# A change to a kernel

A Trainium2 kernel in raw Bass for eight cores. Each change is traced through the code before it is run; then its result is given, and at the end why.

## The inputs

From the reference program:

~~~python
D_MODEL = 1024
BATCH = 8
SEQ = 4096
DEPTH = 1
HEAD_DIM = 64
A_HEADS = D_MODEL // (2 * HEAD_DIM)
A_KV_HEADS = max(1, A_HEADS // 4)
A_WINDOW = 128
B_HEADS = D_MODEL // (2 * HEAD_DIM)
B_PATTERNS = ((128, 1), (512, 4), (2048, 16))
BLOCK = 128
ROPE_THETA = 10000.0
EPS = 1e-6
NEG = -1e30
A_WIDTH = A_HEADS * HEAD_DIM
A_KV_WIDTH = A_KV_HEADS * HEAD_DIM
B_WIDTH = B_HEADS * HEAD_DIM
MIX_WIDTH = A_WIDTH + B_WIDTH
IN_SPLITS = (A_WIDTH, A_KV_WIDTH, A_KV_WIDTH, A_WIDTH, B_WIDTH, B_WIDTH, B_WIDTH, B_WIDTH)
IN_WIDTH = sum(IN_SPLITS)
def setup_inputs(seed: int = 0) -> dict:
    key = jax.random.key(seed)
    ks = jax.random.split(key, 10)
    f32 = jnp.float32
    x = jax.random.normal(ks[0], (BATCH, SEQ, D_MODEL), f32)
    norm_gain = 1.0 + 0.1 * jax.random.normal(ks[1], (DEPTH, D_MODEL), f32)
    w_in = jax.random.normal(ks[2], (DEPTH, D_MODEL, IN_WIDTH), f32) * D_MODEL ** -0.5
    q_norm_a = 1.0 + 0.1 * jax.random.normal(ks[3], (DEPTH, HEAD_DIM), f32)
    k_norm_a = 1.0 + 0.1 * jax.random.normal(ks[4], (DEPTH, HEAD_DIM), f32)
    sinks_a = 0.5 * jax.random.normal(ks[5], (DEPTH, A_HEADS), f32)
    q_norm_b = 1.0 + 0.1 * jax.random.normal(ks[6], (DEPTH, HEAD_DIM), f32)
    k_norm_b = 1.0 + 0.1 * jax.random.normal(ks[7], (DEPTH, HEAD_DIM), f32)
    w_out = jax.random.normal(ks[8], (DEPTH, MIX_WIDTH, D_MODEL), f32) * MIX_WIDTH ** -0.5
    return {"x": x, "norm_gain": norm_gain, "w_in": w_in,
            "q_norm_a": q_norm_a, "k_norm_a": k_norm_a, "sinks_a": sinks_a,
            "q_norm_b": q_norm_b, "k_norm_b": k_norm_b, "w_out": w_out}
~~~

## The kernel

This version passes the check below. Parts that the changes do not touch are left out, as marked.

~~~python
import math
import numpy as np
import ml_dtypes
import concourse.bass as bass
import concourse.mybir as mybir
from collections import namedtuple
from contextlib import ExitStack
from concourse.bass_utils import run_bass_kernel_spmd
F32 = mybir.dt.float32
BF16 = mybir.dt.bfloat16
AF = mybir.ActivationFunctionType
ALU = mybir.AluOpType
S = 4096
D = 1024
E_IN = 3328
NCORES = 8
EPS = 1e-6
TB = 512
NTB = S // TB
NR, NA, NJJ = 4, 4, 32
C_QA, C_KA, C_VA, C_GA, C_QB, C_KB, C_VB, C_GB = 0, 512, 640, 768, 1280, 1792, 2304, 2816
QA, QB, KB = ([(_c + 128 * _i, _g, _k, _t + _i) for _i in range(4)]
              for _c, _g, _k, _t in ((C_QA, 0, "q", 0), (C_QB, 2, "q", 4), (C_KB, 3, "k", 1)))
QK = [(C_KA, 1, "k", 0), QA[0], QA[1], KB[0], QA[2], QA[3], KB[1], QB[0], QB[1], KB[2], QB[2], KB[3], QB[3]]
NQK = len(QK)
# ... lines 26 to 30 left out
def make_groups():
    groups = []
    add = lambda n, kind, *which: groups.extend((n, kind, i) for i in which)
    add(0, "qk", 0, 1, 2)
    add(1, "turn", 0, 1, 2, 3)
    add(1, "qk", 0, 1, 2)
    for pair in ((3, 6), (4, 5)):
        for n in range(2):
            add(n, "qk", *pair)
    for n in range(2):
        add(n, "gate", 0, 1)
    add(0, "qk", 7, 8)
    add(1, "qk", 7, 8)
    for n in range(2):
        add(n, "gate", 2, 3)
    for i in range(2):
        add(i, "va", 0)
        add(0, "vb", 2 * i)
        add(0, "qk", 9 + i)
        add(0, "vb", 2 * i + 1)
        add(1, "qk", 9 + i)
    for n in range(2):
        add(n, "gate", 4, 5)
    for i in range(2):
        add(1, "vb", 2 * i)
        add(0, "qk", 11 + i)
        add(1, "vb", 2 * i + 1)
        add(1, "qk", 11 + i)
    for n in range(2):
        add(n, "gate", 6, 7)
    for n in range(2, NTB):
        for i in range(NQK):
            add(n, "qk", i)
# ... lines 64 to 70 left out
GROUPS = make_groups()
NG = len(GROUPS)
of_kind = lambda kind: [(_n, _i) for _n, _kind, _i in GROUPS if _kind == kind]
CHUNKS, VTILES, GATES = of_kind("qk"), of_kind("vb"), of_kind("gate")
CHAIN, VTILE, GATED = ({_x: _k for _k, _x in enumerate(_list)} for _list in (CHUNKS, VTILES, GATES))
TURNED = {_i: _g for _g, (_n, _kind, _i) in enumerate(GROUPS) if _kind == "turn"}
GEND = [1 + max(_g for _g in range(NG) if GROUPS[_g][0] == _n) for _n in range(NTB)]
FIRST_CHUNK = [0, 0] + [_n * NQK for _n in range(2, NTB)]
LAST_GATES = [(0, 6)] + [(_n, 4) for _n in range(2, NTB)]
LAST_CHUNKS = [2 * NQK - 1] + [(_n + 1) * NQK - 1 for _n in range(2, NTB)]
def chunks_beside(lag, all_gates):
    beside, left = [], []
    for n, kind, i in GROUPS:
        now = []
        if kind == "qk":
            left.append(CHAIN[n, i])
            now = left[:-lag]
        elif kind == "gate" and (all_gates or (n, i) in LAST_GATES):
            now = left
        left = left[len(now):]
        beside.append(now)
    return beside
def build_nc():
    nc = bass.Bass("TRN2", target_bir_lowering=False)
    dt = lambda name, shape, dtype, kind: nc.dram_tensor(name, shape, dtype, kind=kind).ap()
    x = dt("x", [S, D], F32, "ExternalInput")
    w_in = dt("w_in", [D, E_IN], F32, "ExternalInput")
    w_out = dt("w_out", [D, D], F32, "ExternalInput")
    gain_b = dt("gain_b", [128, D], F32, "ExternalInput")
    gvec = dt("gvec", [128, 4], F32, "ExternalInput")
    sinks_rep = dt("sinks_rep", [128, 4], F32, "ExternalInput")
    cosT = dt("cosT", [128, S], F32, "ExternalInput")
# ... lines 103 to 109 stand in the diff
    KTs = dt("KTs", [5, 128, S], BF16, "Internal")
    GTs = dt("GTs", [8, 128, S], BF16, "Internal")
    VAs = dt("VAs", [S, 128], BF16, "Internal")
    VBs = dt("VBs", [S, 4, 128], BF16, "Internal")
    MTs = dt("MTs", [8, 128, S // 2], BF16, "Internal")
    with ExitStack() as ctx:
        sem = lambda n: ctx.enter_context(nc.semaphore(n))
        sems = lambda n, k: [sem(f"{n}{i}") for i in range(k)]
        sb = lambda n, s, d: ctx.enter_context(nc.sbuf_tensor(n, s, d))
        early = dict(Qc0=sb("Qc0", [128, S // NWIN], BF16), Kc0=sb("Kc0", [128, S], BF16),
                     Gc0=sb("Gc0", [128, S // NWIN], BF16), V1_0=sb("V1_0", [128, 17, 128], BF16),
                     mask_a=sb("mask_a", [128, 2, 512], BF16), ones_sb=sb("ones_sb", [128, 64], BF16),
                     sinkb=sb("sinkb", [128, 4], F32))
        with ExitStack() as c1:
            PB = projection_buffers(nc, c1)
        AB = attention_buffers(nc, ctx, early)
        OB = output_buffers(nc, ctx)
# ... lines 127 to 133 stand in the diff
        def tensor(e):
            P["tensor"](e)
            A["tensor"](e)
            O["tensor"](e)
        def scalar(e):
            P["scalar"](e)
            A["scalar"](e)
            O["scalar"](e)
        def vector(e):
            P["vector"](e)
            A["vector"](e)
            O["vector"](e)
        def gpsimd(e):
            P["gpsimd"](e)
            A["gpsimd"](e)
        def sync(e):
            P["sync"](e, lambda: A["sync"](e, True))
            A["sync"](e, False)
            O["sync"](e)
        with nc.Block() as block:
            block.tensor(tensor)
            block.scalar(scalar)
            block.vector(vector)
# ... lines 157 to 179 stand in the diff
        kp16=[sb(f"kp16_{i}", [128, TB], BF16) for i in range(NKP)],
# ... lines 181 to 200 stand in the diff
    s_tr, s_x0, s_x1v, s_x1s = sem("s_tr"), sem("s_x0"), sem("s_x1v"), sem("s_x1s")
    is_q = lambda k: QK[CHUNKS[k][1]][2] == "q"
    position = lambda n, i: CHAIN[n, i] - FIRST_CHUNK[n]
    qs_of_slot = lambda k: sum(is_q(x) for x in range(k % NSO, k + 1, NSO))
    ks_upto = lambda k: sum(not is_q(x) for x in range(k + 1))
    def wait_o16_free(e, k):
        if k >= NSO:
            if is_q(k - NSO):
                e.wait_ge(d_o16[k % NSO], 16 * qs_of_slot(k - NSO))
            else:
                e.wait_ge(s_kp, ks_upto(k - NSO))
    def wait_pj_free(e, g):
        if g < NPJ:
            return
        n, kind, i = GROUPS[g - NPJ]
        if kind == "qk":
            e.wait_ge(s_ta, CHAIN[n, i] + 1)
        elif kind == "vb":
            e.wait_ge(s_vb, VTILE[n, i] + 1)
        elif kind == "va":
            e.wait_ge(s_va, n + 1)
        elif kind == "turn":
# ... lines 223 to 228 stand in the diff
        if n == 0:
            e.wait_ge(s_x0, 4)
        elif n == 1:
            e.wait_ge(s_x1v, 2)
            e.wait_ge(s_x1s, 2)
        else:
            wait_turned(e, n)
    def wait_turned(e, n):
        e.wait_ge(d_xsT[n % NXB], 64 * len(range(n, 1, -NXB)))
    def load_x_tile(e, k):
        xv = T["x"].rearrange("(n j a r) d -> n r a j d", j=NJJ, a=NA, r=NR)
        for a in range(NA):
            e.dma_start(out=xt[k % NXT][32 * a:32 * a + 32, :], in_=xv[k // 4][k % 4][a]).then_inc(d_xt[k % NXT], 16)
    def stored(e, n):
        for s in range(NSO):
            e.wait_ge(d_o16[s], 16 * sum(is_q(k) for k in range(s, n * NQK, NSO)))
        for s in range(NKP):
            e.wait_ge(d_kp[s], 16 * len(range(s, ks_upto(n * NQK - 1), NKP)))
        for s in range(NSG):
            e.wait_ge(d_g16[s], 16 * len(range(s, n * 8, NSG)))
        for s in range(NVS):
            e.wait_ge(d_vst[s], 16 * len(range(s, n * 4, NVS)))
        for s in range(2):
            e.wait_ge(d_vast[s], 16 * len(range(s, n, 2)))
    def tensor(e):
        def project_fm(n, g, col):
            wait_pj_free(e, g)
            wait_xsT(e, n)
            if n == 0:
                e.wait_ge(d_w[wblock(col)], 16)
            for dc in range(8):
# ... lines 260 to 274 stand in the diff
                e.wait_ge(d_w[wblock(C_VB)], 16)
                e.wait_ge(d_w[wblock(C_VB + 256)], 16)
            for dc in range(8):
                i = e.matmul(pj(g)[:], lhsT=xsT[n % NXB][:, dc, j * 128:(j + 1) * 128], rhs=w16[:, dc, C_VB:C_VB + 512],
                             start=(dc == 0), stop=(dc == 7))
            i.then_inc(s_pj, 1)
        def project_va(n, g):
            wait_pj_free(e, g)
            for j in range(4):
                for dc in range(8):
                    i = e.matmul(pj(g)[:, 128 * j:128 * j + 128], lhsT=xsT[n % NXB][:, dc, j * 128:(j + 1) * 128],
                                 rhs=w16[:, dc, C_VA:C_VA + 128], start=(dc == 0), stop=(dc == 7))
            i.then_inc(s_pj, 1)
        def turn_x(g, j):
            wait_pj_free(e, g)
            e.wait_ge(s_xs16, 4 + j + 1)
            for c in range(8):
                i = e.transpose(out=tr_ps[g % NPJ][:, c, :], in_=xs16[j][:, c * 128:(c + 1) * 128], identity=ident_sb[:])
            i.then_inc(s_pj, 1)
        e.wait_ge(d_ident, 16)
        for j in range(4):
            e.wait_ge(s_xs16, j + 1)
            for c in range(8):
                i = e.transpose(out=tr_ps[j][:, c, :], in_=xs16[j][:, c * 128:(c + 1) * 128], identity=ident_sb[:])
            i.then_inc(s_tr, 1)
        for g, (n, kind, i) in enumerate(GROUPS):
            if kind == "qk":
                project_fm(n, g, QK[i][0])
            elif kind == "vb":
                project_vb(n, g, i)
            elif kind == "va":
                project_va(n, g)
            elif kind == "turn":
                turn_x(g, i)
# ... lines 309 to 315 stand in the diff
            if k >= 1:
                e.wait_ge(s_ss, k)
            e.activation(out=junk16[:], in_=xt[k % NXT][:], func=AF.Square, accum_out=ss[:, k:k + 1]).then_inc(s_ss, 1)
        def rms(k0, k1):
            e.wait_ge(s_ss, k1)
            e.activation(out=rstd[:, k0:k1], in_=ss[:, k0:k1], func=AF.Ln, scale=1.0 / D, bias=EPS).then_inc(s_ln, k1 - k0)
            e.wait_ge(s_ln, k1)
            e.activation(out=rstd[:, k0:k1], in_=rstd[:, k0:k1], func=AF.Exp, scale=-0.5).then_inc(s_rs, k1 - k0)
        def square_and_copy(n, g, i):
            k = CHAIN[n, i]
# ... lines 326 to 337 stand in the diff
        def inverse_norm(k):
            cs = k % NCH
            e.wait_ge(s_ms, k + 1)
            if k >= NCH:
                e.wait_ge(s_o16, k - NCH + 1)
            e.activation(out=rinv[cs][:], in_=ms_ps[k % 2][:], func=AF.Ln, bias=EPS).then_inc(s_lnv, 1)
            e.wait_ge(s_lnv, k + 1)
            e.activation(out=rinv[cs][:], in_=rinv[cs][:], func=AF.Exp, scale=-0.5,
                         bias=(-math.log(8.0) if is_q(k) else 0.0)).then_inc(s_rinv, 1)
        def gate(g, x):
            s = x % NSG
            e.wait_ge(s_pj, g + 1)
            if x >= NSG:
                e.wait_ge(d_g16[s], 16 * (x // NSG))
            e.activation(out=g16[s][:], in_=pj(g)[:], func=AF.Silu).then_inc(s_g16, 1)
        def store_gate(x):
            n, gi = GATES[x]
            e.wait_ge(s_g16, x + 1)
            e.dma_start(out=T["GTs"][gi][:, n * TB:(n + 1) * TB], in_=g16[x % NSG][:]).then_inc(d_g16[x % NSG], 16)
        def keep_turned(j):
            e.wait_ge(s_tr, j + 1)
            e.activation(out=xsT[0][:, :, j * 128:(j + 1) * 128], in_=tr_ps[j][:], func=AF.Copy).then_inc(s_x0, 1)
        def keep_second(g, j):
            e.wait_ge(s_pj, g + 1)
            e.activation(out=xsT[1][:, :, j * 128:(j + 1) * 128], in_=tr_ps[g % NPJ][:], func=AF.Copy).then_inc(s_x1s, 1)
        e.dma_start(out=ident_sb[:], in_=T["ident"]).then_inc(d_ident, 16)
        e.dma_start(out=gainb[:], in_=T["gain_b"]).then_inc(d_gain, 16)
# ... lines 365 to 371 left out
        beside = chunks_beside(2, True)
        for g, (n, kind, i) in enumerate(GROUPS):
            if kind == "qk" and i == 0 and 1 < n < NTB - 1:
                rms(4 * (n + 1), 4 * (n + 2))
            for k in beside[g]:
                inverse_norm(k)
            if kind == "qk":
# ... lines 379 to 389 left out
            elif kind == "gate":
# ... lines 391 to 396 left out
                elif 1 < n < NTB - 2 and i >= 4:
                    squares(4 * (n + 2) + i - 4)
        store_gate(len(GATES) - 1)
    def vector(e):
        def scale_x(k):
            e.wait_ge(s_rs, k + 1)
            if k >= 4:
                if k < 8:
                    e.wait_ge(s_tr, k - 3)
                elif k < 12:
                    e.wait_ge(s_pj, TURNED[k - 8] + 1)
# ... lines 408 to 411 left out
            e.scalar_tensor_tensor(out=xs16[k % 4][:], in0=xt[k % NXT][:], scalar=rstd[:, k:k + 1], in1=gainb[:],
                                   op0=ALU.mult, op1=ALU.mult).then_inc(s_xs16, 1)
        def rotate_cos(n, g, i):
            k = CHAIN[n, i]
            cs, gc = k % NCH, QK[i][1]
            e.wait_ge(s_qc, k + 1)
            if i == 0:
                e.wait_ge(d_cs[n % 2], 32 * (n // 2 + 1))
            if k >= NCH:
                e.wait_ge(s_tc, k - NCH + 1)
            e.scalar_tensor_tensor(out=ta[cs][:], in0=pj(g)[:], scalar=gv[:, gc:gc + 1], in1=cosb[n % 2][:],
# ... lines 423 to 432 stand in the diff
            if k >= NCH:
                e.wait_ge(s_o16, k - NCH + 1)
            e.tensor_tensor(out=tc[k % NCH][:], in0=ta[k % NCH][:], in1=tb[k % NCH][:], op=ALU.add).then_inc(s_tc, 1)
        def normalise(k):
# ... lines 437 to 439 left out
            e.tensor_tensor(out=o16[k % NSO][:], in0=tc[k % NCH][:], in1=rinv[k % NCH][:],
                            op=ALU.mult).then_inc(s_o16, 1)
        def copy_vb(n, g, j):
            k = VTILE[n, j]
            e.wait_ge(s_pj, g + 1)
            if k >= NVS:
                e.wait_ge(d_vst[k % NVS], 16 * (k // NVS))
            e.tensor_copy(out=vst[k % NVS][:], in_=pj(g)[:].rearrange("p (m e) -> p m e", m=4)).then_inc(s_vb, 1)
        def copy_va(n, g):
            e.wait_ge(s_pj, g + 1)
            if n >= 2:
                e.wait_ge(d_vast[n % 2], 16 * (n // 2))
            e.tensor_copy(out=vast[n % 2][:], in_=pj(g)[:].rearrange("p (j e) -> p j e", j=4)).then_inc(s_va, 1)
        def keep_turned(j):
            e.wait_ge(s_tr, j + 1)
            e.tensor_copy(out=xsT[0][:, :, j * 128:(j + 1) * 128], in_=tr_ps[j][:]).then_inc(s_x0, 1)
        def keep_second(g, j):
            e.wait_ge(s_pj, g + 1)
            e.tensor_copy(out=xsT[1][:, :, j * 128:(j + 1) * 128], in_=tr_ps[g % NPJ][:]).then_inc(s_x1v, 1)
        scale_x(0)
        scale_x(1)
        keep_turned(0)
# ... lines 462 to 468 stand in the diff
            elif kind == "va":
                copy_va(n, g)
            elif kind == "turn":
# ... lines 472 to 481 stand in the diff
                normalise(k)
            if kind == "qk":
                p = position(n, i)
                if n < 2 and 20 <= p < 24:
                    scale_x(8 + p - 20)
                elif 1 < n < NTB - 1 and i in (1, 3, 5, 7):
# ... lines 488 to 493 stand in the diff
            if x >= NKP:
                e.wait_ge(d_kp[x % NKP], 16 * (x // NKP))
            e.tensor_copy(out=kp16[x % NKP][:].rearrange("p (j a r) -> p r a j", a=NA, r=NR),
                          in_=o16[k % NSO][:].rearrange("p (r a j) -> p r a j", a=NA, r=NR)).then_inc(s_kp, 1)
        for b, c in enumerate(WCOLS):
            if b < 2:
                e.wait_ge(d_xt[b], 64)
            elif b == 2:
                e.wait_ge(d_xt[1], 128)
# ... lines 503 to 510 stand in the diff
        vav = T["VAs"].rearrange("(n j a r) e -> n a j r e", j=NJJ, a=NA, r=NR)
        def load_x(k):
            if k >= NXT:
                e.wait_ge(s_xs16, k - NXT + 1)
            load_x_tile(e, k)
        def load_tables(n):
            if n >= 2:
                e.wait_ge(s_tb, CHAIN[n - 2, NQK - 1] + 1)
            e.dma_start(out=cosb[n % 2][:], in_=T["cosT"][:, n * TB:(n + 1) * TB]).then_inc(d_cs[n % 2], 16)
            e.dma_start(out=sinb[n % 2][:], in_=T["sinT"][:, n * TB:(n + 1) * TB]).then_inc(d_cs[n % 2], 16)
        def store_qk(k):
            n, i = CHUNKS[k]
            cols = slice(n * TB, (n + 1) * TB)
            if is_q(k):
                e.wait_ge(s_o16, k + 1)
                e.dma_start(out=T["QTs"][QK[i][3]][:, cols], in_=o16[k % NSO][:]).then_inc(d_o16[k % NSO], 16)
            else:
                x = ks_upto(k) - 1
                e.wait_ge(s_kp, x + 1)
                e.dma_start(out=T["KTs"][QK[i][3]][:, cols], in_=kp16[x % NKP][:]).then_inc(d_kp[x % NKP], 16)
        def store_vb(n, j):
            k = VTILE[n, j]
            e.wait_ge(s_vb, k + 1)
            e.dma_start(out=vbv[n][j], in_=vst[k % NVS][:]).then_inc(d_vst[k % NVS], 16)
        def store_va(n):
            e.wait_ge(s_va, n + 1)
            e.dma_start(out=vav[n], in_=vast[n % 2][:]).then_inc(d_vast[n % 2], 16)
        def turn_x(k):
            n, j = k // 4, k % 4
            e.wait_ge(s_xs16, k + 1)
            if n >= NXB and j == 0:
                e.wait_ge(s_pj, GEND[n - NXB])
# ... lines 543 to 556 stand in the diff
            for k in beside[g]:
                store_qk(k)
            if kind == "qk":
                p = position(n, i)
                if n < 2 and 12 <= p < 16:
# ... lines 562 to 567 left out
                if 1 < n < NTB - 1 and i in (3, 5, 7, 9):
                    turn_x(4 * (n + 1) + (i - 3) // 2)
                    if n + 2 < NTB:
                        load_x(4 * (n + 2) + (i - 3) // 2)
            elif kind == "vb":
                store_vb(n, i)
            elif kind == "va":
                store_va(n)
# ... lines 576 to 582 stand in the diff
NWIN, NU = 2, 16
Job = namedtuple("Job", "u w c dil n r half mask col0 group first last")
Group = namedtuple("Group", "u w c kind n r last fin")
def make_jobs():
    jobs, groups = [], []
    for u in range(NU):
# ... lines 589 to 599 left out
        for kind, n, r, work in plans:
            for i, (dil, jn, jr, half, mask, col0) in enumerate(work):
                jobs.append(Job(u, w, c, dil, jn, jr, half, mask, col0, len(groups), i == 0, i == len(work) - 1))
            fin = sum(g.kind == "tok" for g in groups)
# ... lines 604 to 608 left out
NFIN = sum(g.kind == "tok" for g in GROUPS_OUT)
UEND = [1 + max(k for k, j in enumerate(JOBS) if j.u == u) for u in range(NU)]
FEND = [4 * (u + 1) for u in range(NU)]
KLOAD = [6 * (u // 8) + (u % 8 // 2 if u % 8 < 4 else u % 8 - 2) for u in range(NU)]
# ... lines 613 to 615 left out
NMX = 4
def attention_buffers(nc, ctx, E):
    sb = lambda n, s, d: ctx.enter_context(nc.sbuf_tensor(n, s, d))
    W = S // NWIN
    B = dict(E)
    B["Pb"] = [sb(f"Pb{i}", [128, 2, 512], BF16) for i in range(NP)]
    B["tot"] = [sb(f"tot{i}", [128, 2, TB], F32) for i in range(2)]
    B["Rt"] = [sb(f"Rt{i}", [128, TB], F32) for i in range(2)]
    B["M1"] = [sb(f"M1_{i}", [128, TB], F32) for i in range(2)]
    B["Mx"] = [sb(f"Mx{i}", [128, TB], BF16) for i in range(NMX)]
    B["Qc"] = [E["Qc0"], sb("Qc1", [128, W], BF16)]
    B["Kc"] = [E["Kc0"], sb("Kc1", [128, S], BF16)]
    B["Gc"] = [E["Gc0"], sb("Gc1", [128, W], BF16)]
    B["V1"] = [E["V1_0"], sb("V1_1", [128, 17, 128], BF16)]
    B["V4"] = [sb(f"V4_{i}", [128, 4, 5, 128], BF16) for i in range(2)]
    B["V16"] = [sb(f"V16_{i}", [128, 16, 2, 128], BF16) for i in range(2)]
    B["mask_b"] = sb("mask_b", [128, NMASK - 1, 2, 512], BF16)
    B["acc"] = sb("acc", [128, 2, W], F32)
    B["mixw"] = sb("mixw", [128, 8, W], BF16)
    B["wo16"] = sb("wo16", [128, 8, D], BF16)
    ps = lambda n: ctx.enter_context(nc.psum_tensor(n, [128, 2, 512], F32))
    B["st_ps"] = [ps(f"st_ps{i}") for i in range(2)]
    B["ol_ps"] = [ps(f"ol_ps{i}") for i in range(2)]
    return B
def attend(nc, sem, sems, T, B, P, d_wo):
    W = S // NWIN
    mask_a, mask_b, sinkb, ones_sb, wo16 = B["mask_a"], B["mask_b"], B["sinkb"], B["ones_sb"], B["wo16"]
    Qc, Kc, Gc, V1, V4, V16 = B["Qc"], B["Kc"], B["Gc"], B["V1"], B["V4"], B["V16"]
    Pb, acc, tot, Rt, M1, Mx, mixw, st_ps, ol_ps = (B[n] for n in ("Pb", "acc", "tot", "Rt", "M1", "Mx", "mixw", "st_ps", "ol_ps"))
    d_c2, d_mb = sem("d_c2"), sem("d_mb")
    d_q, d_k, d_g, d_mx = sems("d_q", 2), sems("d_k", 2), sems("d_g", 2), sems("d_mx", NMX)
    d_v1, d_v4, d_v16 = sems("d_v1", 2), sems("d_v4", 2), sems("d_v16", 2)
    s_sink, s_ones = sem("s_sink"), sem("s_ones")
    s_st, s_exp, s_mask, s_pv = sem("s_st"), sem("s_exp"), sem("s_mask"), sem("s_pv")
# ... lines 650 to 657 stand in the diff
        return sum(G.c >= 4 for G in GROUPS_OUT[:g])
    def wait_banks_free(e, g):
        if g < 2:
            return
        if GROUPS_OUT[g - 2].c >= 4:
            e.wait_ge(s_read, b_groups(g - 1))
        else:
            e.wait_ge(s_m1, GROUPS_OUT[g - 2].fin + 1)
    def tensor(e):
        def scores(k):
            J = JOBS[k]
# ... lines 669 to 677 stand in the diff
            quarter = lambda t: t.rearrange("p (n r i) -> p n r i", r=NR, i=128)
            def qk(t0, queries, col, width):
                for h in range(2):
                    p = slice(64 * h, 64 * h + 64)
                    i = e.matmul(st[:, h, col:col + width], lhsT=keys[p, t0:t0 + 127 * J.dil + 1:J.dil],
                                 rhs=queries(Qc[sl][p, :]), start=True, stop=True)
                return i
            nq = J.n - 4 * J.w
            if J.dil == 1:
                def run(kb, qb, m, col):
                    return qk(TB * J.n + 128 * kb, lambda t: tokens(t)[:, nq, :, 8 * qb:8 * (qb + m)], col, 128 * m)
# ... lines 689 to 693 left out
            elif J.dil == 4:
                def res(n, r, col):
                    return qk(TB * n + r, lambda t: quarter(t)[:, nq, r, :], col, 128)
# ... lines 697 to 703 left out
            else:
                def res16(w, a, col):
                    return qk(W * w + 4 * a + J.r, lambda t: tokens(t)[:, :, 4 * J.r + a, :], col, 128)
# ... lines 707 to 714 left out
        def values(k):
            J = JOBS[k]
            sl, pb, ol = J.u % 2, Pb[k % NP], ol_ps[J.group % 2]
            first_of_unit = k == 0 or JOBS[k - 1].u != J.u
            e.wait_ge(s_mask, k + 1)
            if J.dil == 16 and first_of_unit:
                e.wait_ge(d_v16[sl], 256 * sum(v % 8 >= 4 for v in range(sl, J.u + 1, 2)))
            if J.dil == 1 and J.half == 0 and J.n == 4 * J.w:
                values_loaded(e, J.u)
            if J.dil == 4 and J.half == 0 and J.n == 4 * J.w:
                e.wait_ge(d_v4[sl], 64 * sum(v % 8 >= 4 for v in range(sl, J.u + 1, 2)))
            if k == 0:
                e.wait_ge(s_ones, 1)
                e.wait_ge(P["s_lnv"], NTB * NQK)
                e.wait_ge(P["s_tb"], NTB * NQK)
                e.wait_ge(P["s_va"], NTB)
# ... lines 731 to 755 left out
            elif J.dil == 4:
                def res(n, r, col):
                    tile = heads(V4[sl][:, r, n - 4 * J.w + 1, :])
# ... lines 759 to 792 left out
    def scalar(e):
# ... lines 794 to 796 left out
        def exponentials(k):
            J = JOBS[k]
# ... lines 799 to 802 left out
        def reciprocal(g):
            G = GROUPS_OUT[g]
# ... lines 805 to 821 left out
    def vector(e):
        def mask(k):
            J = JOBS[k]
# ... lines 825 to 830 left out
            e.tensor_tensor(out=Pb[k % NP][:, :, J.col0:], in0=Pb[k % NP][:, :, J.col0:],
                            in1=m[:, :, J.col0:], op=ALU.mult).then_inc(s_mask, 1)
        def keep_residues(g):
            G = GROUPS_OUT[g]
# ... lines 835 to 837 left out
            dst = acc[:].rearrange("p t (n r i) -> p t n r i", r=NR, i=128)[:, :, :, G.r, :]
            src = ol_ps[g % 2][:].rearrange("p t (n i) -> p t n i", i=128)
            e.tensor_copy(out=dst, in_=src).then_inc(s_read, 1)
        def add_residues(g):
            G = GROUPS_OUT[g]
# ... lines 843 to 847 left out
            e.tensor_tensor(out=tot[f % 2][:], in0=ol_ps[g % 2][:], in1=acc[:, :, TB * nq:TB * nq + TB],
                            op=ALU.add).then_inc(s_read, 1)
        def divide(g):
            G = GROUPS_OUT[g]
# ... lines 852 to 856 left out
            e.tensor_tensor(out=M1[f % 2][:], in0=num, in1=Rt[f % 2][:], op=ALU.mult).then_inc(s_m1, 1)
# ... lines 858 to 867 left out
    def gpsimd(e):
        e.memset(ones_sb[:], 1.0).then_inc(s_ones, 1)
        wo_view = T["w_out"].rearrange("(c p) e -> p c e", p=128)
        for G in GROUPS_OUT:
# ... lines 872 to 874 left out
            if f == 8:
                P["stored"](e, NTB)
                e.wait_ge(P["s_pj"], NG)
# ... lines 878 to 881 left out
            if G.w == 0:
                if f >= NMX:
                    e.wait_ge(d_mx[b], 16 * (f // NMX))
                e.tensor_tensor(out=Mx[b][:], in0=M1[f % 2][:], in1=Gc[G.u % 2][:, TB * nq:TB * nq + TB], op=ALU.mult).then_inc(s_mg, 1)
                e.wait_ge(s_mg, f + 1)
                e.dma_start(out=T["MTs"][G.c][:, TB * G.n:TB * G.n + TB], in_=Mx[b][:]).then_inc(d_mx[b], 16)
            else:
                e.tensor_tensor(out=mixw[:, G.c, TB * nq:TB * nq + TB], in0=M1[f % 2][:], in1=Gc[G.u % 2][:, TB * nq:TB * nq + TB],
                                op=ALU.mult).then_inc(s_mg, 1)
        for b in range(NMX):
            e.wait_ge(d_mx[b], 16 * (NFIN // 2 // NMX))
    def mixed(e, n):
        f = FEND[8 * (n // 4) + 6] + n % 4
        if n < NTB // 2:
            e.wait_ge(d_mx[f % NMX], 16 * (f // NMX + 1))
        else:
            e.wait_ge(s_mg, f + 1)
    def done(e, b):
        if b < 2:
            e.wait_ge(s_exp, NJ)
# ... lines 902 to 907 stand in the diff
            sl = i % 2
            if i >= 2:
# ... lines 910 to 926 stand in the diff
            if i >= 2:
                e.wait_ge(s_pv, UEND[last_of(VLOAD, i - 2)])
            t1, n1 = (W * w - 128, 17) if w else (0, 16)
            e.dma_start(out=V1[sl][:, 17 - n1:, :], in_=v_rows(0 if c < 4 else c - 3)[t1:W * (w + 1), :].rearrange(
                "(b i) e -> i b e", i=128)).then_inc(d_v1[sl], 16)
# ... lines 932 to 935 left out
        def load_values16(u):
            w, c, sl = u // 8, u % 8, u % 2
            wait_strided_free(u)
            keys = v_rows(c - 3)[0:W * (w + 1), :].rearrange("(b i r) e -> r i b e", i=128, r=16)
            for r in range(16):
                e.dma_start(out=V16[sl][:, r, 0:w + 1, :], in_=keys[r]).then_inc(d_v16[sl], 16)
        def load_values4(u):
            w, c, sl = u // 8, u % 8, u % 2
            wait_strided_free(u)
            t4, n4 = (W - TB, 5) if w else (0, 4)
            keys = v_rows(c - 3)[t4:W * (w + 1), :].rearrange("(b i r) e -> r i b e", i=128, r=4)
            for r in range(4):
                e.dma_start(out=V4[sl][:, r, 5 - n4:, :], in_=keys[r]).then_inc(d_v4[sl], 16)
        def load_gates(u):
            if u >= 2:
                e.wait_ge(s_mg, FEND[u - 2])
            e.dma_start(out=Gc[u % 2][:], in_=T["GTs"][u % 8][:, W * (u // 8):W * (u // 8) + W]).then_inc(d_g[u % 2], 16)
        if first:
            P["stored"](e, NTB // 2)
            e.dma_start(out=mask_a[:], in_=T["masks"][M_A1]).then_inc(d_c2, 16)
            e.dma_start(out=sinkb[:], in_=T["sinks_rep"]).then_inc(d_c2, 16)
# ... lines 957 to 961 left out
        e.wait_ge(P["s_pj"], NG)
        for u in range(1, NU):
            c = u % 8
            if first_of(KLOAD, u):
# ... lines 966 to 979 left out
            if u == 1:
                P["stored"](e, NTB)
                e.dma_start(out=mask_b[:], in_=T["masks"][1:].rearrange("m p h f -> p m h f")).then_inc(d_mb, 16)
    return dict(tensor=tensor, scalar=scalar, vector=vector, gpsimd=gpsimd, sync=sync, mixed=mixed, done=done)
def output_buffers(nc, ctx):
    sb = lambda n, s, d: ctx.enter_context(nc.sbuf_tensor(n, s, d))
    return dict(mt=[sb(f"mt{i}", [128, 8, TB], BF16) for i in range(2)],
                x3=[sb(f"x3_{i}", [128, D], F32) for i in range(NX)])
NX = 4
def output(nc, sem, sems, T, B, A, d_wo):
    NT = 4 * NTB
    mt, x3, wo16, mixw = B["mt"], B["x3"], B["wo16"], B["mixw"]
    o3 = [B["acc"][:].rearrange("p t (i d) -> p (t i) d", d=D)[:, i, :] for i in range(4)]
    op_ps = B["st_ps"] + B["ol_ps"]
    d_mt, d_x3, d_o3 = sems("d_mt", 2), sems("d_x3", NX), sems("d_o3", 4)
    s_op, s_o3 = sem("s_op"), sem("s_o3")
    def tensor(e):
        e.wait_ge(d_wo, 8 * 16)
        for k in range(NT):
            n, j, pb = k // 4, k % 4, op_ps[k % 4]
            if n < NTB // 2:
# ... lines 1001 to 1003 left out
            rows = mt[n % 2][:, :, j * 128:(j + 1) * 128] if n < NTB // 2 else mixw[:, :, (4 * (n - NTB // 2) + j) * 128:][:, :, :128]
# ... lines 1005 to 1021 left out
    def scalar(e):
        ov = T["out"].rearrange("(n j a r) d -> n r a j d", j=NJJ, a=NA, r=NR)
# ... lines 1024 to 1029 left out
    def sync(e):
        xv = T["x"].rearrange("(n j a r) d -> n r a j d", j=NJJ, a=NA, r=NR)
        mt_view = T["MTs"].rearrange("c p t -> p c t")
        def load_mt(n):
# ... lines 1034 to 1036 left out
            e.dma_start(out=mt[n % 2][:], in_=mt_view[:, :, n * TB:(n + 1) * TB]).then_inc(d_mt[n % 2], 16)
# ... lines 1038 to 1045 left out
        for n in range(NTB):
            if n + 1 < NTB // 2:
# ... lines 1048 to 1050 left out
                if k + NX < NT:
                    load_x(k + NX)
    return dict(tensor=tensor, scalar=scalar, vector=vector, sync=sync)
_NC_CACHE = {}
# ... lines 1055 to 1060 stand in the diff
    pos = token_order().astype(np.float32)
    ang = (pos[:, None] * inv[None, :]).astype(np.float32)
    cos = np.cos(ang.astype(np.float64)).astype(np.float32)
# ... lines 1064 to 1070 stand in the diff
    keys = lambda t0, dil=1: t0 + dil * np.arange(128)
    def seen(k, q, dil, reach):
        d = q[None, :] - k[:, None]
        return ((d >= 0) & (d <= reach * dil) & (d % dil == 0)).astype(np.float32)
    def row(reach):
        return np.concatenate([seen(keys(384), runs(1, 0), 1, reach), seen(keys(512), runs(1, 0, 2), 1, reach),
                               seen(keys(640), runs(1, 1), 1, reach)], axis=1)
    q4, q16 = tok[1].reshape(NR, -1)[0], tok[4:8, 0].reshape(-1)
    prev4, diag4 = seen(keys(0, 4), q4, 4, 128), seen(keys(512, 4), q4, 4, 128)
    prev16, diag16 = seen(keys(0, 16), q16, 16, 128), seen(keys(2048, 16), q16, 16, 128)
    tiles = {M_A1: row(127), M_B1: row(128), M_B4: np.concatenate([prev4, diag4] * 2, axis=1),
# ... lines 1082 to 1098 stand in the diff
        _NC_CACHE["nc"] = build_nc()
    nc = _NC_CACHE["nc"]
    cst = _consts()
# ... lines 1102 to 1110 stand in the diff
    return np.stack([np.asarray(r["out"], dtype=np.float32) for r in res.results], axis=0)
~~~

## The check

Each version is built for the chip and then run in the instruction-level simulator with its race detector on. The run must end, and the outputs must be finite and agree with the reference within bounds. A version can fail by a data race, a semaphore race, a deadlock, NaN or inf, wrong values, a read of memory that it has not written, or a refusal by the build. The simulator fills memory that was never written with NaN and refuses most reads of bytes that still belong to an earlier tile.

## Change 1, to the kernel above

~~~diff
--- before.py
+++ after.py
@@ -103,7 +103,6 @@
     sinT = dt("sinT", [128, S], F32, "ExternalInput")
     masks = dt("masks", [NMASK, 128, 2, 512], BF16, "ExternalInput")
     bones = dt("bones", [128, 128], BF16, "ExternalInput")
-    rmat = dt("rmat", [128, 128], BF16, "ExternalInput")
     ident = dt("ident", [128, 128], BF16, "ExternalInput")
     out = dt("out", [S, D], F32, "ExternalOutput")
     QTs = dt("QTs", [8, 128, S], BF16, "Internal")
@@ -127,7 +126,7 @@
         OB.update(st_ps=AB["st_ps"], ol_ps=AB["ol_ps"], wo16=AB["wo16"], acc=AB["acc"], mixw=AB["mixw"])
         d_wo = sem("d_wo")
         P = project(nc, sem, sems, dict(x=x, w_in=w_in, gain_b=gain_b, gvec=gvec, cosT=cosT, sinT=sinT, bones=bones,
-                                        rmat=rmat, ident=ident, QTs=QTs, KTs=KTs, GTs=GTs, VAs=VAs, VBs=VBs), PB)
+                                        ident=ident, QTs=QTs, KTs=KTs, GTs=GTs, VAs=VAs, VBs=VBs), PB)
         A = attend(nc, sem, sems, dict(masks=masks, sinks_rep=sinks_rep, w_out=w_out, QTs=QTs, KTs=KTs, GTs=GTs,
                                        VAs=VAs, VBs=VBs, MTs=MTs), AB, P, d_wo)
         O = output(nc, sem, sems, dict(x=x, MTs=MTs, out=out), OB, A, d_wo)
@@ -157,23 +156,23 @@
             block.gpsimd(gpsimd)
             block.sync(sync)
     return nc
-NXT, NXB, NCH, NSO, NSG, NVS, NPJ, NKP = 4, 3, 5, 6, 4, 4, 4, 2
+NXT, NXB, NCH, NSO, NSG, NSQ, NVS, NPJ, NKP = 4, 3, 5, 6, 4, 3, 3, 6, 2
 def projection_buffers(nc, c1):
     sb = lambda n, s, d: c1.enter_context(nc.sbuf_tensor(n, s, d))
     with ExitStack() as c0:
-        tr_ps = [c0.enter_context(nc.psum_tensor(f"tr_ps{i}", [128, 8, 128], BF16)) for i in range(4)]
+        tr_ps = [c0.enter_context(nc.psum_tensor(f"tr_ps{i}", [128, 8, 128], BF16)) for i in range(NPJ)]
     ps = lambda n, s: c1.enter_context(nc.psum_tensor(n, s, F32))
     return dict(
         w16=sb("w16", [128, 8, E_IN], BF16), gainb=sb("gainb", [128, D], F32), gv=sb("gv", [128, 4], F32),
-        bones_sb=sb("bones_sb", [128, 128], BF16), rmat_sb=sb("rmat_sb", [128, 128], BF16),
-        ident_sb=sb("ident_sb", [128, 128], BF16),
+        bones_sb=sb("bones_sb", [128, 128], BF16), ident_sb=sb("ident_sb", [128, 128], BF16),
         xt=[sb(f"xt{i}", [128, D], F32) for i in range(NXT)],
         xs16=[sb(f"xs16_{i}", [128, D], BF16) for i in range(4)],
         junk16=sb("junk16", [128, D], BF16), ss=sb("ss", [128, 32], F32), rstd=sb("rstd", [128, 32], F32),
         xsT=[sb(f"xsT{i}", [128, 8, TB], BF16) for i in range(NXB)],
         cosb=[sb(f"cosb{i}", [128, TB], F32) for i in range(2)], sinb=[sb(f"sinb{i}", [128, TB], F32) for i in range(2)],
-        sq16=[sb(f"sq16_{i}", [128, TB], BF16) for i in range(NCH)],
+        sq16=[sb(f"sq16_{i}", [128, TB], BF16) for i in range(NSQ)],
         qc16=[sb(f"qc16_{i}", [128, TB], BF16) for i in range(NCH)],
+        qr16=[sb(f"qr16_{i}", [128, TB], BF16) for i in range(NCH)],
         rinv=[sb(f"rinv{i}", [128, TB], F32) for i in range(NCH)], ta=[sb(f"ta{i}", [128, TB], F32) for i in range(NCH)],
         tb=[sb(f"tb{i}", [128, TB], F32) for i in range(NCH)], tc=[sb(f"tc{i}", [128, TB], F32) for i in range(NCH)],
         o16=[sb(f"o16_{i}", [128, TB], BF16) for i in range(NSO)],
@@ -181,20 +180,21 @@
         g16=[sb(f"g16_{i}", [128, TB], BF16) for i in range(NSG)],
         vst=[sb(f"vst{i}", [128, 4, 128], BF16) for i in range(NVS)], vast=[sb(f"vast{i}", [128, 4, 128], BF16) for i in range(2)],
         tr_ps=tr_ps, pj_ps=[ps(f"pj_ps{i}", [128, TB]) for i in range(NPJ)],
-        ms_ps=[ps(f"ms_ps{i}", [128, TB]) for i in range(2)], rot_ps=[ps(f"rot_ps{i}", [128, TB]) for i in range(2)])
+        ms_ps=[ps(f"ms_ps{i}", [128, TB]) for i in range(2)])
 def project(nc, sem, sems, T, B):
-    w16, gainb, gv, bones_sb, rmat_sb, ident_sb = (B[n] for n in ("w16", "gainb", "gv", "bones_sb", "rmat_sb", "ident_sb"))
+    w16, gainb, gv, bones_sb, ident_sb = (B[n] for n in ("w16", "gainb", "gv", "bones_sb", "ident_sb"))
     xt, xs16, junk16, ss, rstd, xsT = (B[n] for n in ("xt", "xs16", "junk16", "ss", "rstd", "xsT"))
-    cosb, sinb, sq16, qc16, rinv, ta, tb, tc = (B[n] for n in ("cosb", "sinb", "sq16", "qc16", "rinv", "ta", "tb", "tc"))
+    cosb, sinb, sq16, qc16, qr16, rinv, ta, tb, tc = (
+        B[n] for n in ("cosb", "sinb", "sq16", "qc16", "qr16", "rinv", "ta", "tb", "tc"))
     o16, kp16, g16, vst, vast = (B[n] for n in ("o16", "kp16", "g16", "vst", "vast"))
-    tr_ps, pj_ps, ms_ps, rot_ps = (B[n] for n in ("tr_ps", "pj_ps", "ms_ps", "rot_ps"))
+    tr_ps, pj_ps, ms_ps = (B[n] for n in ("tr_ps", "pj_ps", "ms_ps"))
     d_w, d_ident, d_gain = sems("d_w", len(WCOLS)), sem("d_ident"), sem("d_gain")
     d_xt, d_cs = sems("d_xt", NXT), sems("d_cs", 2)
-    d_const = sem("d_const")
+    d_const, d_qr = sem("d_const"), sems("d_qr", NCH)
     d_o16, d_kp, d_g16, d_vst = sems("d_o16", NSO), sems("d_kp", NKP), sems("d_g16", NSG), sems("d_vst", NVS)
     d_vast, d_xsT = sems("d_vast", 2), sems("d_xsT", NXB)
     s_ss, s_ln, s_rs, s_xs16 = sem("s_ss"), sem("s_lnss"), sem("s_rstd"), sem("s_xs16")
-    s_pj, s_ms, s_rot = sem("s_pj"), sem("s_ms"), sem("s_rot")
+    s_pj, s_ms = sem("s_pj"), sem("s_ms")
     s_sq, s_qc, s_lnv, s_rinv = sem("s_sq"), sem("s_qc"), sem("s_lnv"), sem("s_rinv")
     s_ta, s_tb, s_tc, s_o16, s_kp = sem("s_ta"), sem("s_tb"), sem("s_tc"), sem("s_o16"), sem("s_kp")
     s_g16, s_vb, s_va = sem("s_g16"), sem("s_vb"), sem("s_va")
@@ -223,6 +223,8 @@
             e.wait_ge(s_x1s if i % 2 else s_x1v, i // 2 + 1)
         else:
             e.wait_ge(s_g16, GATED[n, i] + 1)
+    def wait_halves_swapped(e, k):
+        e.wait_ge(d_qr[k % NCH], 32 * (k // NCH + 1))
     def pj(g):
         return pj_ps[g % NPJ]
     def wait_xsT(e, n):
@@ -260,15 +262,11 @@
                 i = e.matmul(pj(g)[:], lhsT=w16[:, dc, col:col + 128], rhs=xsT[n % NXB][:, dc, :],
                              start=(dc == 0), stop=(dc == 7))
             i.then_inc(s_pj, 1)
-        def norm_and_rotate(k):
+        def mean_squares(k):
             e.wait_ge(s_sq, k + 1)
             if k >= 2:
                 e.wait_ge(s_lnv, k - 1)
-            e.matmul(ms_ps[k % 2][:], lhsT=bones_sb[:], rhs=sq16[k % NCH][:], start=True, stop=True).then_inc(s_ms, 1)
-            e.wait_ge(s_qc, k + 1)
-            if k >= 2:
-                e.wait_ge(s_tb, k - 1)
-            e.matmul(rot_ps[k % 2][:], lhsT=rmat_sb[:], rhs=qc16[k % NCH][:], start=True, stop=True).then_inc(s_rot, 1)
+            e.matmul(ms_ps[k % 2][:], lhsT=bones_sb[:], rhs=sq16[k % NSQ][:], start=True, stop=True).then_inc(s_ms, 1)
         def project_vb(n, g, j):
             wait_pj_free(e, g)
             if n == 0:
@@ -309,7 +307,7 @@
             else:
                 project_fm(n, g, GATE[i])
             if g and GROUPS[g - 1][1] == "qk":
-                norm_and_rotate(CHAIN[GROUPS[g - 1][0], GROUPS[g - 1][2]])
+                mean_squares(CHAIN[GROUPS[g - 1][0], GROUPS[g - 1][2]])
     def scalar(e):
         def squares(k):
             e.wait_ge(d_xt[k % NXT], 64 * (k // NXT + 1))
@@ -326,12 +324,12 @@
             cs = k % NCH
             e.wait_ge(s_pj, g + 1)
             if k == 0:
-                e.wait_ge(d_const, 3 * 16)
+                e.wait_ge(d_const, 2 * 16)
+            if k >= NSQ:
+                e.wait_ge(s_ms, k - NSQ + 1)
+            e.activation(out=sq16[k % NSQ][:], in_=pj(g)[:], func=AF.Square).then_inc(s_sq, 1)
             if k >= NCH:
-                e.wait_ge(s_ms, k - NCH + 1)
-            e.activation(out=sq16[cs][:], in_=pj(g)[:], func=AF.Square).then_inc(s_sq, 1)
-            if k >= NCH:
-                e.wait_ge(s_rot, k - NCH + 1)
+                wait_halves_swapped(e, k - NCH)
             gc = QK[i][1]
             e.activation(out=qc16[cs][:], in_=pj(g)[:], func=AF.Identity,
                          scale=gv[:, gc:gc + 1]).then_inc(s_qc, 1)
@@ -423,10 +421,10 @@
                                    op0=ALU.mult, op1=ALU.mult).then_inc(s_ta, 1)
         def rotate_sin(k):
             n = CHUNKS[k][0]
-            e.wait_ge(s_rot, k + 1)
+            wait_halves_swapped(e, k)
             if k >= NCH:
                 e.wait_ge(s_tc, k - NCH + 1)
-            e.tensor_tensor(out=tb[k % NCH][:], in0=rot_ps[k % 2][:], in1=sinb[n % 2][:], op=ALU.mult).then_inc(s_tb, 1)
+            e.tensor_tensor(out=tb[k % NCH][:], in0=qr16[k % NCH][:], in1=sinb[n % 2][:], op=ALU.mult).then_inc(s_tb, 1)
         def add(k):
             e.wait_ge(s_ta, k + 1)
             e.wait_ge(s_tb, k + 1)
@@ -462,7 +460,7 @@
         scale_x(2)
         keep_turned(1)
         scale_x(3)
-        added, beside = chunks_beside(1, True), chunks_beside(3, True)
+        turned, added, beside = chunks_beside(2, True), chunks_beside(3, True), chunks_beside(4, True)
         for g, (n, kind, i) in enumerate(GROUPS):
             if kind == "vb":
                 copy_vb(n, g, i)
@@ -472,10 +470,10 @@
                 scale_x(4 + i)
                 if i % 2 == 0:
                     keep_second(g, i)
-            if g and GROUPS[g - 1][1] == "qk":
-                rotate_sin(CHAIN[GROUPS[g - 1][0], GROUPS[g - 1][2]])
             if kind == "qk":
                 rotate_cos(n, g, i)
+            for k in turned[g]:
+                rotate_sin(k)
             for k in added[g]:
                 add(k)
             for k in beside[g]:
@@ -488,6 +486,12 @@
                     scale_x(4 * (n + 1) + i // 2)
     def gpsimd(e):
         w_view = T["w_in"].rearrange("(c p) e -> p c e", p=128)
+        def swap_halves(k):
+            e.wait_ge(s_qc, k + 1)
+            if k >= NCH:
+                e.wait_ge(s_tb, k - NCH + 1)
+            for p in (0, 64):
+                e.dma_start(out=qr16[k % NCH][p:p + 64, :], in_=qc16[k % NCH][64 - p:128 - p, :]).then_inc(d_qr[k % NCH], 16)
         def to_token_order(k):
             x = ks_upto(k) - 1
             e.wait_ge(s_o16, k + 1)
@@ -503,8 +507,9 @@
             e.dma_start(out=w16[:, :, c:c + 256], in_=w_view[:, :, c:c + 256]).then_inc(d_w[b], 16)
         for k in range(NTB * NQK):
             p = position(*CHUNKS[k])
-            for x in range(k - 4, k + 1) if k in LAST_CHUNKS else (k - 4,):
-                if p >= 4 and not is_q(x):
+            swap_halves(k)
+            for x in range(k - 5, k + 1) if k in LAST_CHUNKS else (k - 5,):
+                if p >= 5 and not is_q(x):
                     to_token_order(x)
     def sync(e, load_first_pair):
         vbv = T["VBs"].rearrange("(n j a r) m e -> n r a j m e", j=NJJ, a=NA, r=NR)
@@ -543,14 +548,14 @@
             e.dma_start_transpose(out=xsT[n % NXB][:, :, j * 128:(j + 1) * 128], in_=xs16[k % 4][:]).then_inc(d_xsT[n % NXB], 16)
         for k in range(2):
             load_x(k)
-        for dst, src in ((gv, "gvec"), (bones_sb, "bones"), (rmat_sb, "rmat")):
+        for dst, src in ((gv, "gvec"), (bones_sb, "bones")):
             e.dma_start(out=dst[:], in_=T[src]).then_inc(d_const, 16)
         e.wait_ge(d_xt[1], 64)
         load_tables(0)
         for k in range(4, 8):
             load_x(k)
         load_tables(1)
-        beside = chunks_beside(5, False)
+        beside = chunks_beside(6, False)
         for g, (n, kind, i) in enumerate(GROUPS):
             if kind == "qk" and i == 0 and 1 < n < NTB - 1:
                 load_tables(n + 1)
@@ -576,7 +581,7 @@
             elif kind == "gate" and i == 4 and n == NTB - 2:
                 load_first_pair()
     return dict(tensor=tensor, scalar=scalar, vector=vector, gpsimd=gpsimd, sync=sync, stored=stored,
-                s_pj=s_pj, s_g16=s_g16, s_lnv=s_lnv, s_tb=s_tb, s_va=s_va)
+                s_pj=s_pj, s_g16=s_g16, s_lnv=s_lnv, s_tb=s_tb, s_va=s_va, s_vb=s_vb)
 M_A1, M_B1, M_B4, M_B4F, M_B16, M_B16F = range(6)
 NMASK = 6
 LAG, NP = 3, 6
@@ -650,8 +655,7 @@
     s_read = sem("s_read")
     s_ln, s_rec, s_m1, s_mg = sem("s_ln"), sem("s_rec"), sem("s_m1"), sem("s_mg")
     def keys_loaded(e, u):
-        i = KLOAD[u]
-        e.wait_ge(d_k[i % 2], 16 * sum(2 if x % 6 < 2 else 1 for x in range(i % 2, i + 1, 2)))
+        e.wait_ge(d_k[KLOAD[u] % 2], 32 * (KLOAD[u] // 2 + 1))
     def values_loaded(e, u):
         e.wait_ge(d_v1[VLOAD[u] % 2], 16 * (VLOAD[u] // 2 + 1))
     def b_groups(g):
@@ -669,9 +673,11 @@
             sl, st, keys = J.u % 2, st_ps[k % 2], Kc[KLOAD[J.u] % 2]
             if k == 0:
                 e.wait_ge(P["s_g16"], 8 * NTB)
+                e.wait_ge(P["s_va"], NTB)
+                e.wait_ge(P["s_vb"], 4 * NTB)
             if k == 0 or JOBS[k - 1].u != J.u:
                 keys_loaded(e, J.u)
-                e.wait_ge(d_q[sl], 16 * (J.u // 2 + 1))
+                e.wait_ge(d_q[sl], 32 * (J.u // 2 + 1))
             if k >= 2:
                 e.wait_ge(s_exp, k - 1)
             tokens = lambda t: t.rearrange("p (n q j) -> p n q j", q=16, j=NJJ)
@@ -902,6 +908,7 @@
         else:
             e.wait_ge(s_read, b_groups(len(GROUPS_OUT)))
     def sync(e, first):
+        of_head = lambda t, h: t.rearrange("(t h i) s -> h t i s", t=2, h=2)[h]
         v_rows = lambda m: T["VBs"][:, m - 1, :] if m else T["VAs"]
         def load_keys(u):
             w, c, i = u // 8, u % 8, KLOAD[u]
@@ -910,17 +917,16 @@
                 e.wait_ge(s_st, UEND[last_of(KLOAD, i - 2)])
             k0 = 0 if w == 0 or c >= 4 else W - TB
             ks = slice(k0, W * (w + 1))
-            if c < 4:
-                src = T["KTs"][0][64 * (c // 2):64 * (c // 2) + 64, ks]
-                e.dma_start(out=Kc[sl][0:64, ks], in_=src).then_inc(d_k[sl], 16)
-                e.dma_start(out=Kc[sl][64:128, ks], in_=src).then_inc(d_k[sl], 16)
-            else:
-                e.dma_start(out=Kc[sl][:, ks], in_=T["KTs"][c - 3][:, ks]).then_inc(d_k[sl], 16)
+            for h in range(2):
+                src = of_head(T["KTs"][0], c // 2) if c < 4 else of_head(T["KTs"][c - 3], h)
+                e.dma_start(out=Kc[sl][64 * h:64 * h + 64, ks], in_=src[:, :, ks]).then_inc(d_k[sl], 16)
         def load_queries(u):
             w, c, sl = u // 8, u % 8, u % 2
             if u >= 2:
                 e.wait_ge(s_st, UEND[u - 2])
-            e.dma_start(out=Qc[sl][:], in_=T["QTs"][c][:, W * w:W * w + W]).then_inc(d_q[sl], 16)
+            for h in range(2):
+                e.dma_start(out=Qc[sl][64 * h:64 * h + 64, :],
+                            in_=of_head(T["QTs"][c], h)[:, :, W * w:W * w + W]).then_inc(d_q[sl], 16)
         def load_values(u):
             w, c, i = u // 8, u % 8, VLOAD[u]
             sl = i % 2
@@ -1055,6 +1061,8 @@
 def token_order():
     n, r, a, j = np.meshgrid(np.arange(NTB), np.arange(NR), np.arange(NA), np.arange(NJJ), indexing="ij")
     return (TB * n + 16 * j + 4 * a + r).reshape(-1)
+def features():
+    return np.arange(128).reshape(2, 2, 32).transpose(1, 0, 2).reshape(-1)
 def _consts():
     half = 32
     inv = (np.float32(10000.0) ** (-np.arange(half, dtype=np.float32) / np.float32(half))).astype(np.float32)
@@ -1064,7 +1072,7 @@
     sin = np.sin(ang.astype(np.float64)).astype(np.float32)
     idx = np.arange(128) % 32
     cosT = np.ascontiguousarray(cos[:, idx].T)
-    sinT = np.ascontiguousarray(sin[:, idx].T)
+    sinT = np.ascontiguousarray((sin[:, idx] * np.where(np.arange(128) < 64, -1, 1)).T.astype(np.float32))
     bf = ml_dtypes.bfloat16
     tok = token_order().reshape(NTB, NR * NA, NJJ)
     runs = lambda n, b, m=1: tok[n, :, 8 * b:8 * (b + m)].reshape(-1)
@@ -1082,17 +1090,9 @@
              M_B4F: np.concatenate([diag4] * 4, axis=1), M_B16: np.concatenate([prev16, diag16] * 2, axis=1),
              M_B16F: np.concatenate([diag16] * 4, axis=1)}
     masks = np.stack([np.stack([tiles[i], tiles[i]], axis=1) for i in range(NMASK)]).astype(bf)
-    head = np.arange(128) // 64
+    head = features() // 64
     bones = ((head[:, None] == head[None, :]).astype(np.float32) / 64.0).astype(bf)
-    rmat = np.zeros((128, 128), np.float32)
-    for do in range(128):
-        h, d = do // 64, do % 64
-        if d < 32:
-            rmat[h * 64 + d + 32, do] = -1.0
-        else:
-            rmat[h * 64 + d - 32, do] = 1.0
-    rmat = rmat.astype(bf)
-    return dict(cosT=cosT, sinT=sinT, masks=masks, bones=bones, rmat=rmat, ident=np.eye(128, dtype=np.float32).astype(bf))
+    return dict(cosT=cosT, sinT=sinT, masks=masks, bones=bones, ident=np.eye(128, dtype=np.float32).astype(bf))
 def kernel(x, norm_gain, w_in, q_norm_a, k_norm_a, sinks_a, q_norm_b, k_norm_b, w_out):
     x = np.asarray(x, dtype=np.float32)
     if "nc" not in _NC_CACHE:
@@ -1102,9 +1102,12 @@
     f32 = lambda a: np.ascontiguousarray(np.asarray(a, dtype=np.float32))
     gain_b = np.ascontiguousarray(np.broadcast_to(f32(norm_gain).reshape(1, D), (128, D)))
     gvec = np.stack([np.tile(f32(q_norm_a).reshape(64), 2), np.tile(f32(k_norm_a).reshape(64), 2),
-                     np.tile(f32(q_norm_b).reshape(64), 2), np.tile(f32(k_norm_b).reshape(64), 2)], axis=1)
+                     np.tile(f32(q_norm_b).reshape(64), 2), np.tile(f32(k_norm_b).reshape(64), 2)], axis=1)[features()]
+    columns = np.arange(E_IN)
+    for c, _, _, _ in QK:
+        columns[c:c + 128] = c + features()
     sinks_rep = np.ascontiguousarray(np.repeat(f32(sinks_a).reshape(4, 2).T, 64, axis=0))
-    common = dict(w_in=f32(w_in).reshape(D, E_IN), w_out=f32(w_out).reshape(D, D), gain_b=gain_b,
+    common = dict(w_in=np.ascontiguousarray(f32(w_in).reshape(D, E_IN)[:, columns]), w_out=f32(w_out).reshape(D, D), gain_b=gain_b,
                   gvec=np.ascontiguousarray(gvec), sinks_rep=sinks_rep, **cst)
     in_maps = [dict(x=np.ascontiguousarray(x[i]), **common) for i in range(NCORES)]
     res = run_bass_kernel_spmd(nc, in_maps, core_ids=list(range(NCORES)))
~~~

### Trace

**1. The hunks, in order.**
- `rmat` goes from DRAM, from `project` and from `_consts`.
- Constants: `NPJ` 4→6, `NVS` 4→3, new `NSQ` = 3. `tr_ps` has `NPJ` tiles; `rmat_sb` and `rot_ps` go; `qr16` (5 slots) comes with `d_qr`; `s_rot` goes.
- Tensor: `norm_and_rotate` becomes `mean_squares`.
- Scalar: `d_const` count 2, `sq16` on `NSQ`, and `qc16` freed by `d_qr`.
- Vector: `rotate_sin` reads `qr16`; lags are now 2, 3, 4.
- GpSimd: `swap_halves`; token order at lag 5. Sync: stores at lag 6, two constants.
- Attention: `s_va`, `s_vb` waits; keys and queries load as two half DMAs by `of_head`; `d_k`, `d_q` count 32.
- Host: `features()`, signed `sinT`, permuted `bones`, `gvec`, `w_in` columns.

**2. PSUM.** Six `pj_ps` plus two `ms_ps`, 2 KiB each, make eight banks. A `tr_ps` tile is 8·128·2 = 2048 bytes, one bank, so `tr_ps[i]` lies under `pj_ps[i]`. The prologue fills tiles 0 to 3. Group 0 waits `s_x0` ≥ 4 before its matmul, so all four have been read. Turn groups are g = 3, 4, 5, 6 on banks 3, 4, 5, 0; g = 6 waits `s_ta` for chunk 0. Group 9 on bank 3 waits `s_x1v` ≥ 1 for turn 0. Each bank has a guard.

**3. SBUF, in bytes.** Projection: `w16` 53248, `gainb` 4096, `gv` 16, `bones_sb` and `ident_sb` 512, `xt` 16384, `xs16` 8192, `junk16` 2048, `ss` and `rstd` 256, `xsT` 24576, tables 8192, `sq16` 3072, `qc16` 5120, `qr16` 5120, four f32 rings 40960, `o16` 6144, `kp16` 2048, `g16` 4096, `vst` 3072, `vast` 2048. These add to 189200. The early buffers are 4096+8192+4096+4352+2048+128+16 = 22928. Total 212128 against about 212,800 (the Trainium skill's SBUF page gives about 208 KiB usable). About 700 bytes remain: tight, but inside, with little padding possible on `gv` and `sinkb`.

**4. The swap ring.** Can `qr16` or `qc16` be overwritten early? `swap_halves(k)` waits `s_qc` ≥ k+1 and, from k = 5, `s_tb` ≥ k-4, so `rotate_sin(k-5)` has read the slot. Scalar rewrites `qc16[k % 5]` after `d_qr[k % 5]` ≥ 32·((k-5)//5+1). At k = 5 that is 32, at k = 103 it is 32·20 = 640. Could a later swap satisfy this wait? Swap k needs `s_qc` k+1, which follows that very wait. `rotate_sin(k)` also finishes before swap k+5 is issued. Both DMAs must land to reach each multiple of 32, so neither a data nor a semaphore race appears here.

**5. `sq16` with three slots.** `sq(k)` waits `s_ms` ≥ k-2, that is `mean_squares(k-3)`, issued after the group behind chunk k-3. `mean_squares(k)` waits `s_lnv` ≥ k-1, which scalar reaches at chunk k or an earlier gate. No loop of waits.

**6. Vector order.** At chunk k: `rotate_cos(k)`, `rotate_sin(k-2)`, `add(k-3)`, `normalise(k-4)`. The ring waits: `rotate_cos(k)` and `rotate_sin(k)` want `add(k-5)`; adds reach k-4 before chunk k. `add(k)` at chunk k+3 wants `normalise(k-5)`, long issued. A gate flushes all three lists in that order. Scalar's `inverse_norm(k)` wants `normalise(k-5)`, run at vector chunk k-1, which does not need scalar beyond chunk k-1.

**7. First trip on GpSimd.** `rotate_sin(0)` at chunk 2 needs swap 0, which stands behind the weight loads. Those wait at most for `d_xt[1]` ≥ 128, tile 5, which sync loads after `s_xs16` ≥ 2. Vector issues `scale_x(1)` before its loop. The start is free.

**8. Token order and stores.** Could they close a cycle? Step k swaps k, then runs `to_token_order(k-5)`, wanting `normalise(k-5)` at vector chunk k-1 or at a gate before it; that needs swaps at most to k-2. In blocks 0 and 1 the K chunks are 0, 3, 6, 7, 8, 9, 18, 19, 22, 23. Token order of 8, at step 13, needs the store of 6, which sync issues at chunk 12 after step 11. A gate behind chunk C flushes `normalise(C)`, needing slot C-6: a q store is issued at sync chunk C, a K copy at step C-1. Lag 6 just suffices. At k = 25 the loop covers 20 to 25; K 22 needs store 18 (sync chunk 24), K 23 needs store 19 (chunk 25). For n ≥ 2, p = 5 to 11 cover 0 to 6 and p = 12 covers 7 to 12. Nothing is skipped.

**9. Other counts.** `copy_vb` waits `d_vst[k % 3]` ≥ 16·(k//3), and `stored` uses the same `NVS`. `d_const` gets two increments and is waited at 32. `load_tables` waits the last `s_tb` of block n-2, after both tables were read.

**10. Handover to attention.** `st_ps` covers banks 0 to 3, formerly `pj` 0 to 3, and `ol_ps` banks 4 to 7. `scores(0)` waits gates, `s_va` and `s_vb`; `values(0)` waits `s_lnv` and `s_tb`, of which `s_lnv` covers the `ms_ps` banks, 6 and 7. With six slots `wait_pj_free` reaches only group NG-7, so a last chunk at NG-6 or NG-5 would rest on `s_vb` or `s_va` following it on vector. The group tail is in lines 64 to 70, left out. The printed lines show no unread bank; this remains a doubt.

**11. Reused SBUF.** `qr16` sits at about 125712 to 130832, counted from the projection base, under `mixw` (106752 to 139520). `mixw` is written only for `G.w == 1`, after GpSimd waits `stored(NTB)` at f = 8; all stores imply all rotations. `V4` and `Qc1` loads follow `s_pj` ≥ NG.

**12. Feature layout.** `features()` gives place (t, h, i) the feature 64h+32t+i. Columns, gains and `bones` all follow it. `cosT` uses p % 32 = i. Place p < 64 gets `qc16[64:128]` with −sin, the rest `qc16[0:64]` with +sin: x1·cos − x2·sin and x2·cos + x1·sin. `rotate_sin` reads two SBUF operands, both from partition 0, so no quadrant hazard of the VectorE page applies.

**13. Half loads.** `of_head(t, h)` has shape [2, 32, S], restoring order (t, i) within head h, for Q and K alike. For c < 4 both halves take head c//2, as before. The target is [64, n] against [2, 32, n]; the printed `store_vb` likewise pairs [4, 32, 4, 128] with [128, 4, 128], and the partition stays in dim 0 on the SBUF side. Every load adds 32, and `KLOAD` alternates slots, so 32·(i//2+1) is exact: 32 for i = 0, 192 for i = 11. `d_q` ends at 32·8 = 256.

**14. Weighing.** No certain fault was met. Remaining doubts are the margin of about 700 bytes and the unseen group tail. The riskiest new access is the read of `qr16` in `rotate_sin`; `e.wait_ge(d_qr[k % NCH], 32 * (k // NCH + 1))` closes it. The forecast is a pass.

Verdict before the run: it passes the check (chance of passing: 85 in 100).

### Result

The version passed the check.

## Why change 1 passed

A near version failed with a data race:

~~~text
PsumBankConflict: PSUM bank conflict (core 0): PE WRITE(st_ps1) and the earlier DVE READ(pj_ps2) both use PSUM bank 2, partitions 0-31, and nothing orders them: the earlier instruction is DVE instruction #482 and engine PE is only synchronized with DVE instructions through #478.
Prior Instruction I-13092 : DVE TensorCopy out=[dt.bfloat16@vst1_set:[[512, 128], [1, 512]]] in=[dt.float32@pj_ps2_set:[[512, 128], [1, 512]]]  update:S[s_vb]++1
[cut]
~~~

From that version to this one:

~~~diff
--- before.py
+++ after.py
@@ -582,5 +582,5 @@
                 load_first_pair()
     return dict(tensor=tensor, scalar=scalar, vector=vector, gpsimd=gpsimd, sync=sync, stored=stored,
-                s_pj=s_pj, s_g16=s_g16, s_lnv=s_lnv, s_tb=s_tb, s_va=s_va)
+                s_pj=s_pj, s_g16=s_g16, s_lnv=s_lnv, s_tb=s_tb, s_va=s_va, s_vb=s_vb)
 M_A1, M_B1, M_B4, M_B4F, M_B16, M_B16F = range(6)
 NMASK = 6
@@ -674,4 +674,6 @@
             if k == 0:
                 e.wait_ge(P["s_g16"], 8 * NTB)
+                e.wait_ge(P["s_va"], NTB)
+                e.wait_ge(P["s_vb"], 4 * NTB)
             if k == 0 or JOBS[k - 1].u != J.u:
                 keys_loaded(e, J.u)
~~~

The easiest place to break is the PSUM handover from projection to attention. `NPJ` goes from 4 to 6, so `wait_pj_free` makes TensorE wait only for the readers of groups up to NG-7; the last six groups' readers are left to the waits of `scores(0)`. `st_ps` lies over banks 0 to 3, where `pj_ps` 0 to 3 were.

The near version's `scores(0)` had `e.wait_ge(P["s_g16"], 8 * NTB)` but neither VectorE count. Its message names the pair: a PE write of `st_ps1` against the DVE copy from `pj_ps2` that increments `s_vb`. Both use bank 2, and PE was synchronized only through DVE instruction #478 while the copy is #482.

The differing lines export `s_vb` and add `e.wait_ge(P["s_vb"], 4 * NTB)` (32) and `e.wait_ge(P["s_va"], NTB)` (8) before the first score. The `s_vb` wait closes the reported pair; no run shows that `s_va` was needed.

In the older passing kernel the four slots made TensorE wait up to group NG-5. The tail of `GROUPS` is left out, so it is only likely that its last four were gates, covered by `s_g16`.

The rule is the PSUM page's: two engines must be kept apart per bank and quadrant.

The trace in hindsight. The forecast was right. Step 10 decided it: it found `st_ps` on banks 0 to 3, the reach to NG-7, and `scores(0)` waiting for `s_va` and `s_vb`. It tied the shorter reach to a last chunk's reader, not to the V copy that the near version's message names, and step 14 ranked `qr16` as the riskiest access instead, which is not where the near version broke.

Recounted: 212128 bytes, about 700 spare, 640 for `d_qr` at k = 103, 192 for `d_k`, 256 for `d_q`.

The pass settles, for the simulator, the margin of about 700 bytes and step 10's doubt about a last chunk. That doubt rested on the left-out group tail. A run on a chip: not run.

To carry over. When a ring of PSUM slots is lengthened and a later phase reuses its banks, recount which last readers the ring's own waits still cover, and check that the later phase's first write waits for each remaining kind of reader.
